# A change to a kernel

A Trainium2 kernel in Tile for eight cores. Each change is traced through the code before it is run; then its result is given, and at the end why.

## The inputs

From the reference program:

~~~python
D_MODEL = 1024
BATCH = 1
SEQ = 2048
DEPTH = 1
CTX_LEN = 256
GRID_W = 64
RET_HEADS = 4
RET_DK = 128
RET_DV = 128
RET_CHUNK = 128
RET_W = RET_HEADS * RET_DV
RET_SCALE = RET_DK ** -0.5
ATT_HEADS = 8
ATT_KV_HEADS = 2
ATT_GROUP = ATT_HEADS // ATT_KV_HEADS
ATT_HD = 64
ATT_W = ATT_HEADS * ATT_HD
ATT_SCALE = ATT_HD ** -0.5
Q_BLOCK = 128
MIX_W = RET_W + ATT_W
D_FF = 4 * D_MODEL
ROPE_BASE = 10000.0
EPS = 1e-6
RQ_OFF = 0
RK_OFF = RQ_OFF + RET_HEADS * RET_DK
RV_OFF = RK_OFF + RET_HEADS * RET_DK
RG_OFF = RV_OFF + RET_W
AQ_OFF = RG_OFF + RET_W
AK_OFF = AQ_OFF + ATT_W
AV_OFF = AK_OFF + ATT_KV_HEADS * ATT_HD
D_IN = AV_OFF + ATT_KV_HEADS * ATT_HD
SPLIT_IDX = [RK_OFF, RV_OFF, RG_OFF, AQ_OFF, AK_OFF, AV_OFF]
kernel_name = "hybrid_retention_gqa_dit_layer"
_drawn_inputs = setup_float32
def setup_float32(seed: int = 0) -> dict:
    key = jax.random.key(0)
    ks = jax.random.split(key, 17)
    f32 = jnp.float32
    nrm = lambda k, shape, s: jax.random.normal(k, shape, f32) * s
    base_rate = -(5.0 + jnp.arange(RET_HEADS, dtype=f32)) * np.float32(np.log(2.0))
    return {
        "x": nrm(ks[0], (BATCH, SEQ, D_MODEL), 1.0),
        "c": nrm(ks[1], (BATCH, D_MODEL), 1.0),
        "ctx": nrm(ks[2], (BATCH, CTX_LEN, D_MODEL), 1.0),
        "c_ctx": nrm(ks[3], (D_MODEL,), 1.0),
        "w_mod": nrm(ks[4], (DEPTH, D_MODEL, 6 * D_MODEL), 0.01),
        "b_mod": nrm(ks[5], (DEPTH, 6 * D_MODEL), 0.02),
        "norm1_g": 1.0 + nrm(ks[6], (DEPTH, D_MODEL), 0.02),
        "norm2_g": 1.0 + nrm(ks[7], (DEPTH, D_MODEL), 0.02),
        "w_in": nrm(ks[8], (DEPTH, D_MODEL, D_IN), D_MODEL ** -0.5),
        "w_out": nrm(ks[9], (DEPTH, MIX_W, D_MODEL), MIX_W ** -0.5),
        "ret_log_rate": base_rate[None, None, :] + nrm(ks[10], (DEPTH, 2, RET_HEADS), 0.05),
        "ret_gn_g": 1.0 + nrm(ks[11], (DEPTH, RET_W), 0.02),
        "q_norm_g": 1.0 + nrm(ks[12], (DEPTH, ATT_HD), 0.02),
        "k_norm_g": 1.0 + nrm(ks[13], (DEPTH, ATT_HD), 0.02),
        "w_ff1": nrm(ks[14], (DEPTH, D_MODEL, D_FF), D_MODEL ** -0.5),
        "w_ff2": nrm(ks[15], (DEPTH, D_FF, D_MODEL), D_FF ** -0.5),
        "final_norm_g": 1.0 + nrm(ks[16], (D_MODEL,), 0.02),
    }
def setup_float32(seed=0):
    import zlib
    import numpy as np
    out = dict(_drawn_inputs(seed))
    spreads = {}
    factors = {'ctx': 4.538,
     'c_ctx': 7.475,
     'norm1_g': 8.0,
     'norm2_g': 8.0,
     'ret_gn_g': 8.0,
     'q_norm_g': 8.0,
     'k_norm_g': 8.0,
     'final_norm_g': 2.86}
    for name, (base, spread) in spreads.items():
        noise = np.random.default_rng([zlib.crc32(name.encode()), seed]).standard_normal(out[name].shape)
        drawn = base * np.exp(spread * noise) if base else spread * noise
        out[name] = jnp.asarray(drawn.astype(out[name].dtype))
    for name, factor in factors.items():
        out[name] = (out[name] * factor).astype(out[name].dtype)
    return out
def setup_inputs():
    return {k: jnp.asarray(v).astype(jnp.bfloat16) for k, v in setup_float32(0).items()}
~~~

## The kernel

This version passes the check below. Parts that the changes do not touch are left out, as marked.

~~~python
import ml_dtypes
import numpy as np
import concourse.bass as bass
from concourse.libnrt import PhysicalAddress, get_dma_mask_from_physical, logical_to_physical_core_id
import concourse.tile as tile
from concourse import mybir
F = mybir.dt.float32
B = mybir.dt.bfloat16
AF = mybir.ActivationFunctionType
ALU = mybir.AluOpType
AX = mybir.AxisListType
GROUPS = [list(range(8))]
D = 1024
# ... lines 14 to 17 left out
def bc(ap, dim, n):
    shape = list(ap.shape)
    shape[dim] = n
    return ap.broadcast_to(shape)
# ... lines 22 to 29 left out
def _tables():
# ... lines 31 to 39 left out
    rope = np.concatenate(
# ... lines 41 to 44 left out
    ctxpos = np.stack([255 - pos, pos], -1).astype(f32)
# ... lines 46 to 54 left out
    reln = np.maximum(j + 128 - i, 0).astype(f32)
    const = np.concatenate([wpos.reshape(128, 4), qpos.reshape(128, 512), relp, reln], -1
    ).astype(ml_dtypes.bfloat16)
    return rope, ctxpos, const
def kernel(tc, ins, outs):
    nc = tc.nc
    rope_np, ctxpos_np, const_np = _tables()
# ... lines 62 to 68 stand in the diff
    class InOrder:
        def __init__(self, eng):
            self.eng, self.on, self.last = eng, False, None
        def put(self, m):
            if self.on and self.last is not None:
                tc.add_manual_dep(m.ins, self.last.ins.name, ORDER, reason="order")
            self.last = m
            return m
        def __getattr__(self, name):
            f = getattr(self.eng, name)
            if name not in ORDERED:
                return f
# ... lines 81 to 87 stand in the diff
    sb = es.enter_context(tc.tile_pool(name="sb", bufs=1))
    ph = es.enter_context(tc.tile_pool(name="ph", bufs=1))
    ps = es.enter_context(tc.tile_pool(name="ps", bufs=1, space=bass.MemoryType.PSUM))
    dr = es.enter_context(tc.tile_pool(name="dr", bufs=1, space=bass.MemoryType.DRAM))
    def T(shape, dt, name, tag=None, bufs=1):
        return sb.tile(shape, dt, name=name, tag=tag or name, bufs=bufs)
    class Region:
        def __init__(self, pool, base):
            self.pool, self.top, self.at, self.turn = pool, base, {}, {}
        def __call__(self, shape, dt, name, tag=None, bufs=1, size=None):
            tag = tag or name
            if tag not in self.at:
                n = size or int(np.prod(shape[1:])) * (4 if dt == F else 2)
                n = (n + 31) // 32 * 32
                self.at[tag] = [self.top + i * n for i in range(bufs)]
                self.top += n * bufs
                self.turn[tag] = 0
            o = self.at[tag][self.turn[tag] % len(self.at[tag])]
            self.turn[tag] += 1
            return self.pool.tile(list(shape), dt, name=f"{name}_{self.turn[tag]}", tag=f"{tag}_{name}_{self.turn[tag]}", bufs=1, offset=o)
    EARLY_BYTES = 43232
    TE = Region(ph, 0)
    TA = Region(ph, EARLY_BYTES)
    def PA(dt=F, shape=(128, 2, 512)):
        return ps.tile(list(shape), dt, name="pa", tag="pa", bufs=2)
    def PB(dt=F, shape=(128, 512)):
        return ps.tile(list(shape), dt, name="pb", tag="pb", bufs=2)
    turn = {"n": 0, "both": True}
    def PC(dt=F, shape=(128, 512)):
# ... lines 117 to 126 stand in the diff
    def soon(f):
        if stepping[0]:
            waiting.append(f)
        else:
            f()
    cc_in = TE([128, 2], B, "cc_in")
    sp.dma_start(out=cc_in[:, 0:1], in_=ins["c"][:, :].rearrange("o p -> p o"))
    sp.dma_start(out=cc_in[:, 1:2], in_=ins["c_ctx"][:].unsqueeze(1))
    wm = [TE([128, 2048], B, f"wm{i}", tag="wm", bufs=2) for i in range(3)]
    bulk(wm[0][:], ins["w_mod"][0, :, 0:2048])
    x = T([128, 2, D], B, "x")
    for t in range(2):
        bulk(x[:, t, :], ins["x"][0, t * 128:(t + 1) * 128, :])
    cx = TE([32, D], B, "cx", tag="rb", size=4096)
    act.dma_start(out=cx[:], in_=ins["ctx"][0])
    rows = TE([64, 128], B, "rows")
# ... lines 143 to 151 stand in the diff
    pool.dma_start(out=gk[:], in_=bc(ins["k_norm_g"][:, :], 0, 128))
    gq = TE([128, 64], B, "gq")
    pool.dma_start(out=gq[:], in_=bc(ins["q_norm_g"][:, :], 0, 128))
    rope = TE([128, 2, 256], F, "rope")
    ctxpos = TE([128, 2], F, "ctxpos")
    rate_o = TE([128, 1], B, "rate_o")
    const = TE([128, 1028], B, "const")
    wpos = const[:, 0:4].rearrange("p (t d) -> p t d", t=2)
    qpos = const[:, 4:516].rearrange("p (d i) -> p d i", d=2)
# ... lines 161 to 183 stand in the diff
        load_win(0, 512)
        load_win(1536, 2048)
    gn = TE([128, 512], B, "gn")
    fg = T([128, D], B, "fg")
    ident = T([128, 128], B, "ident")
    pool.memset(ident[:], 0.0)
    pool.affine_select(out=ident[:], in_=ident[:], compare_op=ALU.not_equal, fill=1.0, base=0, pattern=[[-1, 128]], channel_multiplier=1)
# ... lines 191 to 197 left out
    pool.tensor_scalar(ident_s[:], ident[:], RET_SCALE, None, op0=ALU.mult)
    one = T([128, 1], F, "one")
    vec.memset(one[:], 1.0)
    def rstd(dst, ss, scale):
        act.activation(dst, ss, AF.Ln, scale=scale, bias=eps[0:dst.shape[0], :])
        act.activation(dst, dst, AF.Exp, scale=-0.5)
    KA = [TA([128, 18, 128], B, f"ka{g}") for g in range(2)]
# ... lines 205 to 223 stand in the diff
    with tc.collective(replica_groups=GROUPS, shared_outs=[mod1g[:]], sems=1) as cc:
# ... lines 225 to 239 stand in the diff
    xn = TE([128, 2, D], B, "xn", tag="ra")
    cxn = TE([32, D], B, "cxn", tag="q2", size=4096)
    for t in range(2):
        vec.tensor_scalar(xn[:, t, :], x[:, t, :], rs1[:, t:t + 1], None, op0=ALU.mult)
    vec.tensor_scalar(cxn[:], cx[:], rs1[0:32, 2:3], None, op0=ALU.mult)
    bt_ps = PC()
# ... lines 246 to 275 stand in the diff
    def after_h(ins_, which):
        tc.add_manual_dep(ins_.ins, h_last[which].ins.name, ORDER, reason="later")
    rC, rS = rope[:, :, 0:128], rope[:, :, 128:256]
    aC, aS = arope[:, :, 0:64], arope[:, :, 64:128]
    gqs = TE([128, 64], F, "gqs")
    pool.tensor_scalar(gqs[:], gq[:], ATT_SCALE, None, op0=ALU.mult)
# ... lines 282 to 287 left out
    for (cd, sd, g) in ((kC, kS, gkf), (qC, qS, gqs)):
        pool.tensor_tensor(cd[:], aC, bc(g[:].unsqueeze(1), 1, 2), op=ALU.mult)
        for hf in range(2):
            pool.tensor_tensor(sd[:, :, hf * 32:hf * 32 + 32], aS[:, :, hf * 32:hf * 32 + 32],
                               bc(g[:, 32 - hf * 32:64 - hf * 32].unsqueeze(1), 1, 2), op=ALU.mult)
    def proj(c0, n, dst_view):
        for t in range(2):
            for k in range(8):
                pe.matmul(dst_view(t), hT[:, k, t * 128:(t + 1) * 128], w_in[:, k, c0:c0 + n], start=(k == 0), stop=(k == 7))
    def proj_ctx(c0, n, dst):
        for k in range(8):
            pe.matmul(dst, hT[:, k, 256:288], w_in[:, k, c0:c0 + n], start=(k == 0), stop=(k == 7))
    kvp = PA()
    proj(2560, 256, lambda t: kvp[:, t, 0:256])
    ckv = PB()
    proj_ctx(2560, 256, ckv[0:32, 0:256])
    snd = TA([128, 548], B, "snd")
# ... lines 305 to 307 left out
    sqk = TE([128, 3, 128], F, "sqk", tag="ra")
# ... lines 309 to 312 left out
    vec.tensor_reduce(ssk[:], sqk[:].rearrange("p t (h d) -> p (t h) d", h=2), axis=AX.X, op=ALU.add)
# ... lines 314 to 316 left out
    k1 = TE([128, 2, 2, 64], F, "k1", tag="rb")
    k2 = TE([128, 2, 2, 64], F, "k2", tag="q2")
    vec.tensor_tensor(k1[:], kview, bc(kC[:].unsqueeze(2), 2, 2), op=ALU.mult)
    for hf in range(2):
        vec.tensor_tensor(k2[:, :, :, hf * 32:hf * 32 + 32], kview[:, :, :, 32 - hf * 32:64 - hf * 32],
                          bc(kS[:, :, hf * 32:hf * 32 + 32].unsqueeze(2), 2, 2), op=ALU.mult)
    vec.tensor_tensor(k1[:], k1[:], k2[:], op=ALU.add)
    kr = TE([128, 2, 2, 64], B, "kr")
    vec.tensor_tensor(kr[:], k1[:], bc(rsk[:, 0:2, :].unsqueeze(3), 3, 64), op=ALU.mult)
    kc1 = TE([32, 2, 64], F, "kc1")
    vec.tensor_tensor(kc1[:], ckv[0:32, 0:128].rearrange("p (h d) -> p h d", h=2), bc(gkf[0:32, :].unsqueeze(1), 1, 2), op=ALU.mult)
    kcr = TE([32, 2, 64], B, "kcr")
    vec.tensor_tensor(kcr[:], kc1[:], bc(rsk[0:32, 2, :].unsqueeze(2), 2, 64), op=ALU.mult)
    for t in range(2):
        act.activation(snd[:, 256 + 130 * t:386 + 130 * t].rearrange("p (g c) -> p g c", g=2)[:, :, 0:64],
                       kvp[:, t, 128:256].rearrange("p (g c) -> p g c", g=2), AF.Copy)
    act.activation(vcs[:].rearrange("p (g c) -> p g c", g=2)[:, :, 0:64],
                   ckv[0:32, 128:256].rearrange("p (g c) -> p g c", g=2), AF.Copy)
    kt_ps = PC(B, (128, 288))
    for t in range(2):
        pe.transpose(kt_ps[:, t * 128:(t + 1) * 128], kr[:, t].rearrange("p h d -> p (h d)"), ident[:])
# ... lines 338 to 342 left out
    with tc.collective(replica_groups=GROUPS, shared_outs=[kvg[:], vcg[:]], sems=2) as cc:
        i1 = cc.remote_dma_broadcast_einops(kvg[:], snd[:], remote_sem=cc.sems[0], repeat="R p f -> S p R f")
        i2 = cc.remote_dma_broadcast_einops(vcg[:], vcs[:], remote_sem=cc.sems[1], repeat="R (j p) c -> S (R p) j c", sizes=dict(j=2))
        cc.wait_inc(cc.sems[0], i1, acquire=[kvg[:]])
        cc.wait_inc(cc.sems[1], i2, acquire=[vcg[:]])
# ... lines 348 to 386 left out
    def q_rope(t, eng):
# ... lines 388 to 391 left out
        if eng is pool:
            act.activation(f[:].rearrange("p h d -> p (h d)"), aqp[:, t], AF.Copy)
            src = f[:]
        else:
            src = aqp[:, t].rearrange("p (h d) -> p h d", h=8)
# ... lines 397 to 402 left out
    def q_pairs(t):
        tp = PC(B, (128, 4, 128))
# ... lines 405 to 416 left out
    def rope_ret(eng, src, e, b, dst):
        first = None
        for t in range(2):
            for hf in range(2):
                m = eng.tensor_tensor(b[:, t, :, hf * 64:hf * 64 + 64], src[:, t, :, 64 - hf * 64:128 - hf * 64],
                                  bc(rS[:, t, hf * 64:hf * 64 + 64].unsqueeze(1), 1, 4), op=ALU.mult)
                first = first or m
            eng.tensor_tensor(e[:, t], src[:, t], bc(rC[:, t].unsqueeze(1), 1, 4), op=ALU.mult)
            eng.tensor_tensor(dst[:, t], e[:, t], b[:, t], op=ALU.add)
        return first
    def tr_ret(src, dst, hp):
        tp = PC(B, (128, 2, 256))
        for hh in range(2):
            for t in range(2):
                pe.transpose(tp[:, hh, t * 128:(t + 1) * 128], src[:, t, hp * 2 + hh, :], ident[:])
        soon(lambda: act.activation(dst[:, hp * 2:hp * 2 + 2, :], tp[:], AF.Copy))
    rkp = PA()
    proj(512, 512, lambda t: rkp[:, t, :])
    rk = TA([128, 2, 4, 128], B, "rk")
    rks = TE([128, 2, 4, 128], F, "rks", tag="rb")
    rkb = TE([128, 2, 4, 128], F, "rkb", tag="q2")
    rope_ret(vec, rkp[:].rearrange("p t (h d) -> p t h d", h=4), rks, rkb, rk)
    crp = PB(F, (128, 2, 128))
    for v_ in range(2):
        for k in range(8):
            for h in range(4):
                c0 = 512 + 512 * v_ + 128 * h
                pe.matmul(crp[32 * h:32 * h + 32, v_, :], hT[:, k, 256:288], w_in[:, k, c0:c0 + 128],
                          start=(v_ == 0 and k == 0), stop=(k == 7), skip_group_check=True)
    crk = TE([128, 128], B, "crk")
    act.activation(crk[:], crp[:, 0, :], AF.Copy, scale=RET_SCALE)
# ... lines 448 to 450 left out
    rvp = PA()
    proj(1024, 512, lambda t: rvp[:, t, :])
    rv = TA([128, 2, 4, 128], B, "rv")
    act.activation(rv[:].rearrange("p t h d -> p t (h d)"), rvp[:], AF.Copy)
    m2s = T([128, 32], F, "m2s")
    A2 = T([128, 8], F, "A2")
    m2 = PC()
    for ch in range(32):
        pe.matmul(m2[:, ch:ch + 1], wm[1 + ch // 16][:, ch % 16 * 128:(ch % 16 + 1) * 128], cact[:, 0:1], start=True, stop=True)
# ... lines 460 to 462 left out
    with tc.collective(replica_groups=GROUPS, shared_outs=[mod2g[:]], sems=1) as cc:
        inc = cc.remote_dma_broadcast_einops(mod2g[:], mod2[:], remote_sem=cc.sems[0], repeat="R p f -> S p R f")
        cc.wait_inc(cc.sems[0], inc, acquire=[mod2g[:]])
    vec.tensor_reduce(m2s[:], mod2g[:].rearrange("p r f -> p f r"), axis=AX.X, op=ALU.add)
    vec.tensor_tensor(m2s[:], m2s[:], bT[:, 16:48], op=ALU.add)
    vec.tensor_scalar(A2[:], m2s[:, 16:24], 1.0, None, op0=ALU.add)
    vec.tensor_tensor(A2[:], A2[:], bT[:, 56:64], op=ALU.mult)
    g16 = T([128, 2, 8], B, "g16")
    for gi in range(2):
        vec.tensor_copy(g16[:, gi, :], m2s[:, 24 * gi:24 * gi + 8])
    rvw = T([128, 2, 4, 2, 128], B, "rvw", tag="x2")
    for d_ in range(2):
        pool.tensor_tensor(rvw[:, 1, :, d_, :], rv[:, 1], bc(wdecb[:, 1, d_, :].unsqueeze(2), 2, 128), op=ALU.mult)
    for h in range(4):
        for d_ in range(2):
            act.activation(rvw[:, 0, h, d_, :], rv[:, 0, h, :], AF.Copy, scale=wdecs[:, 0, d_, h:h + 1])
    q_rope(1, pool)
    w_out = T([128, 8, D], B, "w_out", tag="w_out")
    wo_src = ins["w_out"][0].rearrange("(k p) n -> p k n", p=128)
# ... lines 482 to 487 stand in the diff
        n0 = len(chain)
        for i in range(8):
            bulk(w1["a"][:, :, i * 256:(i + 1) * 256], w1_src[:, :, i * 256:(i + 1) * 256])
        tc.add_manual_dep(chain[n0].ins, scan_of["last"].ins.name, SYNC, reason="pace")
    def load_w1b():
        w1["b"] = ph.tile([128, 8, 2048], B, name="w1b", tag="w1b", bufs=1, offset=0)
        for i in range(8):
            bulk(w1["b"][:, :, i * 256:(i + 1) * 256], w1_src[:, :, 2048 + i * 256:2048 + (i + 1) * 256])
# ... lines 496 to 507 left out
    def scan_chunk(n_):
        u, c = n_ // 5, n_ % 5
        t, i = u // 4, u % 4
        if c == 0:
            mx_of[u] = TA([128, 2, 5], F, "mx", bufs=3)
        n = 512 if c < 4 else 256
        S = PA()
# ... lines 515 to 522 left out
    def scan_end(u):
# ... lines 524 to 526 left out
        tp = PB(B, (128, 2, 128))
        for g in range(2):
            pe.transpose(tp[0:65, g, :], qav[:, g], ident[:])
        act.activation(QA_of[u][0:65], tp[0:65], AF.Copy)
    def soft_bank(u, b):
        QA = QA_of[u]
        ST = PB(F, (128, 2, 2, 128))
# ... lines 534 to 536 left out
        P = TA([128, 2, 2, 128], B, "P", tag="P", bufs=4)
# ... lines 538 to 546 left out
    def soft_end(u):
        t, i = u // 4, u % 4
        O = O_of[0][:, u % 3]
        rl = TA([128, 2], F, "rl", tag="rl", bufs=2)
        vec.reciprocal(rl[:], O[:, :, 64:65].rearrange("p a b -> p (a b)"))
        vec.tensor_tensor(mix[t][:, 512:1024].rearrange("p (k i d) -> p i k d", k=2, i=4)[:, i], O[:, :, 0:64],
                          bc(rl[:].unsqueeze(2), 2, 64), op=ALU.mult)
    pend, O_of = [], []
    def flush():
        u, b = pend.pop(0)
        soft_pv(u, b)
        if b == 8:
            soft_end(u)
    ssend = T([128, 8, 2, 128], B, "ssend", tag="tmp")
    srecv = TA([128, 8, 2, 128], B, "srecv")
    def state_mm(h):
        sp_ps = PB(F, (128, 2, 2, 128))
        for t in range(2):
            pe.matmul(sp_ps[:, 0], rk[:, t, h, :], rvw[:, t, h], start=(t == 0), stop=(t == 1))
        pe.matmul(sp_ps[:, 1], crk[32 * h:32 * h + 32, :], crvw[32 * h:32 * h + 32], start=False, stop=True, skip_group_check=True)
        for d_ in range(2):
            scan_of["sent"] = act.activation(ssend[:, d_ * 4 + h], sp_ps[:, :, d_, :], AF.Copy)
    def state_send():
        with tc.collective(replica_groups=GROUPS, shared_outs=[srecv[:]], sems=1) as cc:
# ... lines 571 to 576 stand in the diff
    late_ps = {}
    def late_proj(what, t, k0, k1):
        c0 = 0 if what == "q" else 1536
        if k0 == 0:
            late_ps[what, t] = PC()
        rp = late_ps[what, t]
        for k in range(k0, k1):
            pe.matmul(rp[:], hT[:, k, t * 128:(t + 1) * 128], w_in[:, k, c0:c0 + 512], start=(k == 0), stop=(k == 7))
        if k1 == 8:
            if what == "q":
                act.activation(rqs[:, t].rearrange("p h d -> p (h d)"), rp[:], AF.Copy)
            else:
                vec.tensor_scalar(gate[t][:], rp[:], -80.0, None, op0=ALU.max)
# ... lines 590 to 596 stand in the diff
        else:
            sg = sg_of[t]
            act.activation(sg[:], sg[:], AF.Exp, scale=-1.0)
            pool.tensor_tensor(sg[:], sg[:], gate[t][:], op=ALU.mult)
            pool.tensor_tensor(gate[t][:], sg[:], gn[:], op=ALU.mult)
# ... lines 602 to 625 stand in the diff
    sT = TA([128, 4, 2, 256], B, "sT")
    def head_scores(h):
        sc = PC(F, (128, 2, 256))
        for jt in range(2):
            pe.matmul(sc[:, jt, :], rkT[:, h, jt * 128:(jt + 1) * 128], rqT[:, h, :], start=(jt == 0), stop=True, skip_group_check=True)
        vec.tensor_tensor(sT[:, h], sc[:], Dm[:, h, :].rearrange("p (j i) -> p j i", j=2), op=ALU.mult)
    qd_of = {}
    def q_decay(d_):
        if d_ == 0:
            qd_of[0] = TA([128, 2, 4, 256], B, "qd", tag="srecv")
        qd = qd_of[0]
        pool.tensor_tensor(qd[:, d_], rqT[:], dqs[d_][:], op=ALU.mult)
# ... lines 638 to 644 stand in the diff
            qd = qd_of[0]
            for h in range(4):
                for jt in range(2):
                    pe.matmul(ro[:, h, :], sT[:, h, jt, t * 128:(t + 1) * 128], rv[:, jt, h, :], start=(h == 0 and jt == 0), stop=False, skip_group_check=True)
                for d_ in range(2):
                    pe.matmul(ro[:, h, :], qd[:, d_, h, t * 128:(t + 1) * 128], frecv[:, d_ * 4 + h, :], start=False, stop=(d_ == 1), skip_group_check=True)
            for h in range(4):
                vec.bn_stats(st_[:, h, :], ro[:, h, :])
# ... lines 653 to 655 left out
        ro, mv = ro_of[t]
        if part == 1:
            rg_ = TA([128, 4], F, "rg_", tag="rg_", bufs=2)
            nb_ = TA([128, 4], F, "nb_", tag="nb_", bufs=2)
            ro_of[t, 1] = rg_, nb_
            act.activation(rg_[:], mv[:, :, 1:2].rearrange("p a b -> p (a b)"), AF.Ln, bias=eps[:])
            act.activation(rg_[:], rg_[:], AF.Exp, scale=-0.5)
# ... lines 663 to 665 left out
        if part == 2:
            ro_of[t, 2] = TA([128, 4, 128], B, "rn", tag="rq")
        rn = ro_of[t, 2]
        for h in (2 * part - 4, 2 * part - 3):
            act.activation(rn[:, h, :], ro[:, h, :], AF.Identity, scale=rg_[:, h:h + 1], bias=nb_[:, h:h + 1])
        if part == 3:
# ... lines 672 to 674 left out
    op_ = [None, None]
    h2T = [T([128, 8, 128], B, "h2T0"), None]
# ... lines 677 to 679 left out
    xn2 = x
    def out_a(t):
        mixT[t] = T([128, 8, 128], B, f"mixT{t}", tag="mixT" if t else "mixT0")
        mp = PC(B, (128, 8, 128))
        for k in range(8):
            pe.transpose(mp[:, k, :], mix[t][:, k * 128:(k + 1) * 128], ident[:])
        vec.tensor_copy(mixT[t][:], mp[:])
    def out_b(t, hf, bank, k0=0, k1=8):
        if k0 == 0:
            if hf == 0:
                x2[t] = T([128, D], F, f"x2_{t}", tag="x2" if t else "tmp")
            op_[t] = bank()
        op = op_[t]
        for k in range(k0, k1):
            pe.matmul(op[:], mixT[t][:, k, :], w_out[:, k, hf * 512:(hf + 1) * 512], start=(k == 0), stop=(k == 7))
        if k1 == 8:
            sl = slice(hf * 512, hf * 512 + 512)
            vec.tensor_tensor(x2[t][:, sl], op[:], gb[:, 0, sl], op=ALU.mult)
            vec.tensor_tensor(x2[t][:, sl], x2[t][:, sl], x[:, t, sl], op=ALU.add)
    def out_c(t, part):
        if part < 2:
            sl = slice(part * 512, part * 512 + 512)
            act.activation(junk[:, sl], x2[t][:, sl], AF.Square, accum_out=sh2[:, 2 * t + part:2 * t + part + 1])
            return
        if part == 2:
            vec.tensor_tensor(ss2[:, t:t + 1], sh2[:, 2 * t:2 * t + 1], sh2[:, 2 * t + 1:2 * t + 2], op=ALU.add)
            rstd(rs2[:, t:t + 1], ss2[:, t:t + 1], 1.0 / D)
            vec.tensor_scalar(xn2[:, t, :], x2[t][:], rs2[:, t:t + 1], None, op0=ALU.mult)
# ... lines 708 to 719 stand in the diff
    aT = [None, None]
    ff_ps = {}
    def ffn1(t, q4, bank, u0=0, u1=4):
        if q4 == 0 and u0 == 0:
            aT[t] = T([128, 32, 128], B, "aT1", tag="w_out") if t else ph.tile([128, 32, 128], B, name="aT0", tag="aT0", bufs=1, offset=32768)
        if u0 == 0:
            ff_ps[t] = bank(F, (128, 4, 128))
        fp = ff_ps[t]
        for u in range(u0, u1):
            f = q4 * 4 + u
            for k in range(8):
                pe.matmul(fp[:, u, :], w1["a" if f < 16 else "b"][:, k, f % 16 * 128:(f % 16 + 1) * 128], h2T[t][:, k, :],
                          start=(u == 0 and k == 0), stop=(k == 7), skip_group_check=True)
# ... lines 733 to 741 stand in the diff
        def spread():
            act.activation(grow[:], g_ps[0:16, 0:128], AF.Copy)
            sp.dma_start(out=gdr[:], in_=grow[:])
            sp.dma_start(out=gb[:].rearrange("p a d -> p (a d)"), in_=bc(gdr[:].rearrange("a d -> (a d)").unsqueeze(0), 0, 128))
            load_w1a()
        soon(spread)
# ... lines 748 to 754 stand in the diff
    late_proj("q", 0, 0, 4)
    scan_chunk(2)
    for h in range(4):
        state_mm(h)
    state_send()
    key_copy(0)
    late_proj("q", 0, 4, 8)
    scan_chunk(3)
    late_proj("q", 1, 0, 3)
    scan_chunk(4)
    key_copy(1)
    late_proj("q", 1, 3, 6)
# ... lines 767 to 813 stand in the diff
        soft_bank(u, b)
# ... lines 815 to 822 stand in the diff
        if b == 7 and u < 7:
            scan_end(u + 1)
        for f in fill.pop(st, []):
            f()
    stepping[0] = False
    while waiting:
# ... lines 829 to 851 stand in the diff
    for i in range(8):
        bulk(w2a[:, 2 * i:2 * i + 2, :], w2_src[:, 2 * i:2 * i + 2, :])
    turn["both"] = True
    for q4 in range(8):
        ffn1(1, q4, PB)
    for i in range(8):
        bulk(w2b[:, 2 * i:2 * i + 2, :], w2_src[:, 16 + 2 * i:18 + 2 * i, :])
# ... lines 859 to 862 left out
    def gather(n_, src):
        dst = yg[n_]
        with tc.collective(replica_groups=GROUPS, shared_outs=[dst[:]], sems=1, stream=f"rows{n_}") as cc:
            for arm in tc.SwitchCoreId([mybir.EngineType.Pool], n=128):
# ... lines 867 to 869 left out
                if r:
                    pa_ = PhysicalAddress.from_phys(to, node_id=arm.node_id_4)
                    cc.remote_dma(dst[:, r], src, remote_sem=cc.sems[0], pid=pa_.pnc, routing_id=pa_.rid,
                                  dma_engine_mask=get_dma_mask_from_physical(arm.pa.phys, to))
                else:
                    cc.wait_entry_barrier(synchronizes=[dst[:]])
                    n = sum(get_dma_mask_from_physical(logical_to_physical_core_id(chip + q, arm.node_id_4), to).bit_count() for q in range(1, 8))
                    cc.wait_inc(cc.sems[0], n, acquire=[dst[:]])
# ... lines 878 to 881 left out
    fo = PA()
# ... lines 883 to 888 left out
    for hf in range(2):
        sl = slice(hf * 512, hf * 512 + 512)
        vec.tensor_tensor(tmp[:, sl], fo[:, hf, :], gb[:, 1, sl], op=ALU.mult)
        vec.tensor_tensor(x2[0][:, sl], tmp[:, sl], x2[0][:, sl], op=ALU.add)
        act.activation(junk[:, sl], x2[0][:, sl], AF.Square, accum_out=sq[:, hf:hf + 1])
    vec.tensor_tensor(ss3[:], sq[:, 0:1], sq[:, 1:2], op=ALU.add)
    rstd(rs3[:], ss3[:], 1.0 / D)
    vec.scalar_tensor_tensor(y0[:], x2[0][:], rs3[:], fg[:], op0=ALU.mult, op1=ALU.mult)
    gather(0, y0[:])
    sp.dma_start(out=out_v[0, :, 0], in_=y0[:])
    act.dma_start(out=out_v[0, :, 1:4], in_=yg[0][:, 1:4])
    sp.dma_start(out=out_v[0, :, 4:8], in_=yg[0][:, 4:8])
    out_h = out[0].rearrange("(r t q p) (h c) -> t q h p r c", t=2, q=2, p=64, h=2)
    pairs = T([128, 128], F, "pairs")
    for hf in range(2):
        vec.tensor_tensor(pairs[:, hf * 64:hf * 64 + 64], ident[:, 0:64], ident[:, 64:128], op=ALU.add)
# ... lines 905 to 907 left out
    for hf in range(2):
# ... lines 909 to 911 left out
        pool.tensor_copy(rows2[pr, 1, :], fg[pr, cs])
        for q in range(2):
            sp.dma_start(out=x2p[pr, q, :], in_=x2[1][q * 64:q * 64 + 64, cs])
    fos = [PB() for _ in range(2)]
    def piece_mm(q, f0, f1):
        for f in range(f0, f1):
            for hf in range(2):
                m = pe.matmul(fos[q][hf * 64:hf * 64 + 64, :], aT[1][:, f, q * 64:q * 64 + 64],
                              (w2a if f < 16 else w2b)[:, f % 16, hf * 512:(hf + 1) * 512], start=(f == 0), stop=(f == 31), skip_group_check=True)
        return m
    def piece_out(q, after):
# ... lines 923 to 926 left out
        vec.tensor_tensor(x2p[:, q, :], tq[:], x2p[:, q, :], op=ALU.add)
        act.activation(junk[:, 0:512], x2p[:, q, :], AF.Square, accum_out=sq[:])
        sps = PC()
        m = pe.matmul(sps[:, 0:1], pairs[:], sq[:], start=True, stop=True)
        tc.add_manual_dep(m.ins, after.ins.name, ORDER, reason="order")
        rstd(rq_[:], sps[:, 0:1], 1.0 / D)
        vec.scalar_tensor_tensor(yp[:, q, :], x2p[:, q, :], rq_[:], rows2[:, 1, :], op0=ALU.mult, op1=ALU.mult)
        gather(1 + q, yp[:, q, :])
        for hf in range(2):
            pr = slice(hf * 64, hf * 64 + 64)
            e_ = sp if hf else act
# ... lines 938 to 946 stand in the diff
    es.close()
~~~

## The check

Each version is built for the chip and then run in the instruction-level simulator with its race detector on. The run must end, and the outputs must be finite and agree with the reference within bounds. A version can fail by a data race, a semaphore race, a deadlock, NaN or inf, wrong values, a read of memory that it has not written, or a refusal by the build. The simulator fills memory that was never written with NaN and refuses most reads of bytes that still belong to an earlier tile. Tile gives a tile its slot at its first write; tiles of one tag take their slots in the order in which the code first writes them, while other ready work may be reordered; a deadlock over slots is found when the kernel is built.

## Change 1, to the kernel above

~~~diff
--- before.py
+++ after.py
@@ -62,7 +62,7 @@
     rope_d = nc.inline_tensor(rope_np, name="rope_tab")
     ctxpos_d = nc.inline_tensor(ctxpos_np, name="ctxpos_tab")
     const_d = nc.inline_tensor(const_np, name="const_tab")
-    pool, sp = nc.gpsimd, nc.sync
+    sp = nc.sync
     out = outs[0]
     ORDER = mybir.DependencyInfo(mybir.DependencyClass.NoSync, mybir.DependencyReason.DATA)
     SYNC = mybir.DependencyInfo(mybir.DependencyClass.Sync, mybir.DependencyReason.DATA)
@@ -81,7 +81,7 @@
             return lambda *a, **k: self.put(f(*a, **k))
     ORDERED = {"matmul", "transpose", "activation", "tensor_tensor", "tensor_scalar", "tensor_reduce", "tensor_copy",
                "scalar_tensor_tensor", "reciprocal", "bn_stats", "bn_aggr"}
-    pe, act, vec = InOrder(nc.tensor), InOrder(nc.scalar), InOrder(nc.vector)
+    pe, act, vec, pool = InOrder(nc.tensor), InOrder(nc.scalar), InOrder(nc.vector), InOrder(nc.gpsimd)
     act.preload_act_table_set("natural_log_exp_and_others")
     from contextlib import ExitStack
     es = ExitStack()
@@ -117,10 +117,16 @@
         turn["n"] += 1
         tag = "po" if turn["both"] and turn["n"] % 2 else "pm"
         return ps.tile(list(shape), dt, name=tag, tag=tag, bufs=1)
+    halves = []
+    def PAh(dt=F, shape=(128, 512)):
+        if not halves:
+            two = PA(dt, (128, 2) + tuple(shape[1:]))
+            halves.extend([two[:, 0], two[:, 1]])
+        return halves.pop(0)
     chain = []
-    def bulk(dst, src):
+    def bulk(dst, src, pace=True):
         d = sp.dma_start(out=dst, in_=src)
-        if len(chain) >= 3:
+        if pace and len(chain) >= 3:
             tc.add_manual_dep(d.ins, chain[-3].ins.name, SYNC, reason="pace")
         chain.append(d)
     waiting, stepping = [], [False]
@@ -143,9 +149,6 @@
     act.dma_start(out=rows[0:48, :], in_=ins["b_mod"][0].rearrange("(c p) -> c p", p=128))
     act.dma_start(out=rows[48:56, :], in_=ins["norm1_g"][0].rearrange("(c p) -> c p", p=128))
     act.dma_start(out=rows[56:64, :], in_=ins["norm2_g"][0].rearrange("(c p) -> c p", p=128))
-    arope = TE([128, 2, 128], F, "arope")
-    apid = act.partition_id()
-    act.dma_start(out=arope[:], in_=rope_d[bass.ds(apid * 256, 256), 256:384].rearrange("(t p) f -> p t f", p=128))
     rate = T([128, 8], B, "rate")
     pool.dma_start(out=rate[:], in_=bc(ins["ret_log_rate"][:, :, :].rearrange("o d h -> o (d h)"), 0, 128))
     gk = TE([128, 64], B, "gk")
@@ -161,23 +164,30 @@
     relp, reln = const[:, 516:772], const[:, 772:1028]
     w_in = T([128, 8, 2816], B, "w_in", tag="w_in")
     win_src = ins["w_in"][0].rearrange("(k p) n -> p k n", p=128)
+    bulk(w_in[:, :, 2560:2816], win_src[:, :, 2560:2816], pace=False)
+    arope = TE([128, 2, 128], F, "arope")
+    apid = sp.partition_id()
+    sp.dma_start(out=arope[:], in_=rope_d[bass.ds(apid * 256, 256), 256:384].rearrange("(t p) f -> p t f", p=128))
+    bulk(w_in[:, :, 2048:2304], win_src[:, :, 2048:2304], pace=False)
     def load_win(a, b):
         m = (a + b) // 2
         bulk(w_in[:, :, a:m], win_src[:, :, a:m])
         bulk(w_in[:, :, m:b], win_src[:, :, m:b])
     def later_loads(after):
+        def small(eng_dma):
+            tc.add_manual_dep(eng_dma.ins, after.ins.name, SYNC, reason="pace")
         n0 = len(chain)
-        bulk(w_in[:, :, 2560:2816], win_src[:, :, 2560:2816])
-        tc.add_manual_dep(chain[n0].ins, after.ins.name, SYNC, reason="pace")
-        pid = sp.partition_id()
-        rl_dma = sp.dma_start(out=rope[:], in_=rope_d[bass.ds(pid * 256, 256), 0:256].rearrange("(t p) f -> p t f", p=128))
-        tc.add_manual_dep(rl_dma.ins, after.ins.name, SYNC, reason="pace")
-        load_win(2048, 2560)
+        bulk(w_in[:, :, 2304:2560], win_src[:, :, 2304:2560], pace=False)
+        small(chain[n0])
+        bulk(w_in[:, :, 512:768], win_src[:, :, 512:768], pace=False)
+        small(chain[n0 + 1])
+        pid = apid
         for g in range(4):
-            sp.dma_start(out=ctxpos[32 * g:32 * g + 32, :], in_=ctxpos_d[bass.ds(pid * 32, 32), :])
-        sp.dma_start(out=rate_o[:], in_=bc(ins["ret_log_rate"][:, :, :].rearrange("o d h -> (o d h)")[bass.ds(pid, 1)].unsqueeze(0), 0, 128))
-        sp.dma_start(out=const[:], in_=const_d[:])
-        load_win(512, 1024)
+            small(sp.dma_start(out=ctxpos[32 * g:32 * g + 32, :], in_=ctxpos_d[bass.ds(pid * 32, 32), :]))
+        small(sp.dma_start(out=rate_o[:], in_=bc(ins["ret_log_rate"][:, :, :].rearrange("o d h -> (o d h)")[bass.ds(pid, 1)].unsqueeze(0), 0, 128)))
+        small(sp.dma_start(out=const[:], in_=const_d[:]))
+        bulk(w_in[:, :, 768:1024], win_src[:, :, 768:1024])
+        small(sp.dma_start(out=rope[:], in_=rope_d[bass.ds(pid * 256, 256), 0:256].rearrange("(t p) f -> p t f", p=128)))
         load_win(1024, 1536)
         bulk(wm[1][:], ins["w_mod"][0, :, 2048:4096])
         bulk(wm[2][:], ins["w_mod"][0, :, 4096:6144])
@@ -205,19 +215,22 @@
     QAs = [TA([128, 2, 128], B, f"QA{i}") for i in range(3)]
     warm = TA([128, 512], B, "warm", tag="gate0")
     vec.memset(warm[:], 0.0)
-    wps = PB()
-    def keep_warm(n):
+    wps = PA()[:, 0]
+    def keep_warm(n, after=None):
         for i in range(n):
-            pe.matmul(wps[:, 0:256], warm[:, 0:128], warm[:, 0:256], start=True, stop=True)
+            m = pe.matmul(wps[:, 0:256], warm[:, 0:128], warm[:, 0:256], start=True, stop=True)
+            if after is not None:
+                tc.add_manual_dep(m.ins, after.ins.name, ORDER, reason="order")
     ce = TE([128, 2], F, "ce")
     act.activation(ce[:], cc_in[:], AF.Exp, scale=-1.0)
     vec.tensor_scalar(ce[:], ce[:], 1.0, 1e38, op0=ALU.add, op1=ALU.min)
     vec.reciprocal(ce[:], ce[:])
     cact = TE([128, 2], B, "cact")
-    vec.tensor_tensor(cact[:], ce[:], cc_in[:], op=ALU.mult)
+    c_end = vec.tensor_tensor(cact[:], ce[:], cc_in[:], op=ALU.mult)
+    keep_warm(20)
     m1 = PC()
     for ch in range(16):
-        pe.matmul(m1[:, 2 * ch:2 * ch + 2], wm[0][:, ch * 128:(ch + 1) * 128], cact[:], start=True, stop=True)
+        m1_end = pe.matmul(m1[:, 2 * ch:2 * ch + 2], wm[0][:, ch * 128:(ch + 1) * 128], cact[:], start=True, stop=True)
     mod1 = T([128, 32], F, "mod1")
     ev1 = vec.tensor_copy(mod1[:], m1[:, 0:32])
     mod1g = T([128, 8, 32], F, "mod1g")
@@ -225,15 +238,14 @@
         inc = cc.remote_dma_broadcast_einops(mod1g[:], mod1[:], remote_sem=cc.sems[0], repeat="R p f -> S p R f")
         cc.wait_inc(cc.sems[0], inc, acquire=[mod1g[:]])
     later_loads(ev1)
-    pool.dma_start(out=gn[:], in_=bc(ins["ret_gn_g"][:, :], 0, 128))
-    pool.dma_start(out=fg[:], in_=bc(ins["final_norm_g"][:].unsqueeze(0), 0, 128))
     junk = T([128, D], B, "junk")
     ssx = T([128, 3], F, "ssx")
     vec.memset(ssx[:], 1.0)
     for t in range(2):
         act.activation(junk[:], x[:, t, :], AF.Square, accum_out=ssx[:, t:t + 1])
     cx2 = TE([32, D], F, "cx2", tag="q2", size=4096)
-    vec.tensor_tensor(cx2[:], cx[:], cx[:], op=ALU.mult)
+    m = vec.tensor_tensor(cx2[:], cx[:], cx[:], op=ALU.mult)
+    tc.add_manual_dep(m.ins, c_end.ins.name, ORDER, reason="later")
     vec.tensor_reduce(ssx[0:32, 2:3], cx2[:], axis=AX.X, op=ALU.add)
     rs1 = T([128, 3], F, "rs1")
     rstd(rs1[:], ssx[:], 1.0 / D)
@@ -246,30 +258,30 @@
     pe.matmul(bt_ps[:, 0:64], rows[:], ident[0:64, 0:64], start=True, stop=True)
     bT = T([128, 64], F, "bT")
     vec.tensor_copy(bT[:], bt_ps[:, 0:64])
-    keep_warm(24)
-    xt_ps = PA(B, (128, 8, 256))
+    vec.tensor_scalar(bT[:, 8:16], bT[:, 8:16], 1.0, None, op0=ALU.add)
+    keep_warm(14, m1_end)
+    xt_ps = [PB(B, (128, 4, 256)) for _ in range(2)]
     for k in range(8):
         for t in range(2):
-            pe.transpose(xt_ps[:, k, t * 128:(t + 1) * 128], xn[:, t, k * 128:(k + 1) * 128], ident[:])
+            pe.transpose(xt_ps[k % 2][:, k // 2, t * 128:(t + 1) * 128], xn[:, t, k * 128:(k + 1) * 128], ident[:])
     cxt_ps = PC(B, (128, 8, 32))
     for k in range(8):
-        pe.transpose(cxt_ps[:, k, :], cxn[:, k * 128:(k + 1) * 128], ident[0:32, 0:32])
-    keep_warm(30)
+        m = pe.transpose(cxt_ps[:, k, :], cxn[:, k * 128:(k + 1) * 128], ident[0:32, 0:32])
+    keep_warm(12, m)
     m1s = T([128, 16, 2], F, "m1s")
     m1r = vec.tensor_reduce(m1s[:].rearrange("p a b -> p (a b)"), mod1g[:].rearrange("p r f -> p f r"), axis=AX.X, op=ALU.add)
     vec.tensor_tensor(m1s[:], m1s[:], bc(bT[:, 0:16].unsqueeze(2), 2, 2), op=ALU.add)
     for ms in ([pool.memset(KA[g][64:128, :, :], 1.0) for g in range(2)] + [pool.memset(QAs[i][64:128], 0.0) for i in range(3)]):
         tc.add_manual_dep(ms.ins, m1r.ins.name, SYNC, reason="later")
     A1 = T([128, 8, 2], F, "A1")
-    vec.tensor_scalar(A1[:], m1s[:, 8:16, :], 1.0, None, op0=ALU.add)
-    vec.tensor_tensor(A1[:], A1[:], bc(bT[:, 48:56].unsqueeze(2), 2, 2), op=ALU.mult)
+    vec.tensor_tensor(A1[:], m1s[:, 8:16, :], bc(bT[:, 48:56].unsqueeze(2), 2, 2), op=ALU.mult)
     hT = T([128, 8, 288], B, "hT", tag="hT")
     h_last = {}
     for k in range(8):
         if k % 2 == 0:
-            h_last["v"] = vec.tensor_scalar(hT[:, k, 0:256], xt_ps[:, k, :], A1[:, k, 0:1], m1s[:, k, 0:1], op0=ALU.mult, op1=ALU.add)
+            h_last["v"] = vec.tensor_scalar(hT[:, k, 0:256], xt_ps[k % 2][:, k // 2, :], A1[:, k, 0:1], m1s[:, k, 0:1], op0=ALU.mult, op1=ALU.add)
         else:
-            h_last["a"] = act.activation(hT[:, k, 0:256], xt_ps[:, k, :], AF.Identity, scale=A1[:, k, 0:1], bias=m1s[:, k, 0:1])
+            h_last["a"] = act.activation(hT[:, k, 0:256], xt_ps[k % 2][:, k // 2, :], AF.Identity, scale=A1[:, k, 0:1], bias=m1s[:, k, 0:1])
     cxh = TE([128, 8, 32], F, "cxh")
     vec.tensor_tensor(cxh[:], cxt_ps[:], bc(A1[:, :, 1:2], 2, 32), op=ALU.mult)
     h_last["v"] = vec.tensor_tensor(hT[:, :, 256:288], cxh[:], bc(m1s[:, 0:8, 1:2], 2, 32), op=ALU.add)
@@ -482,6 +494,9 @@
     w1_src = ins["w_ff1"][0].rearrange("(k p) n -> p k n", p=128)
     for i in range(4):
         bulk(w_out[:, 2 * i:2 * i + 2, :], wo_src[:, 2 * i:2 * i + 2, :])
+    for dst, src in ((gn, bc(ins["ret_gn_g"][:, :], 0, 128)), (fg, bc(ins["final_norm_g"][:].unsqueeze(0), 0, 128))):
+        d = sp.dma_start(out=dst[:], in_=src)
+        tc.add_manual_dep(d.ins, chain[-3].ins.name, SYNC, reason="pace")
     w1 = {}
     def load_w1a():
         w1["a"] = T([128, 8, 2048], B, "w1a", tag="w_in")
@@ -571,6 +586,7 @@
             inc = cc.remote_dma_broadcast_einops(srecv[:].rearrange("p r a f -> p r (a f)"), ssend[:].rearrange("p r a f -> p r (a f)"),
                                                  remote_sem=cc.sems[0], rearrange="R p S f -> S p R f")
             cc.wait_inc(cc.sems[0], inc, acquire=[srecv[:]])
+            pool.put(cc.last_trigger)
     rqs = TE([128, 2, 4, 128], F, "rqs", tag="ra")
     rq = TA([128, 2, 4, 128], B, "rq")
     gate = [TA([128, 512], B, f"gate{t}") for t in range(2)]
@@ -590,7 +606,7 @@
     sg_of = {}
     def gate_act(t, part):
         if part == 0:
-            sg_of[t] = TE([128, 512], F, "sg", tag="rb", size=4096)
+            sg_of[t] = TA([128, 512], F, "sg", tag="rkT") if t else TE([128, 512], F, "sg", tag="rb", size=4096)
             act.activation(sg_of[t][:], gate[t][:], AF.Exp, scale=-1.0)
         elif part == 1:
             act.activation(sg_of[t][:], sg_of[t][:], AF.Ln, bias=one[:])
@@ -602,24 +618,25 @@
     scan_of = {}
     def state_scan(part):
         if part == 0:
-            stt = TE([128, 8, 128], F, "stt", tag="ra")
+            stt = TE([128, 8, 128], F, "stt", tag="wm")
             scan_of["stt"] = stt
-            scan_of["fsend"] = TA([128, 8, 128], B, "fsend", tag="rk")
-            for e in (vec, pool):
+            scan_of["fsend"] = TE([128, 8, 128], B, "fsend", tag="wm")
+            for e in (vec, act):
                 epid = e.partition_id()
                 scan_of[e] = e.snap(epid // 4, min_val=0, max_val=1)
             vec.tensor_reduce(stt[:, 0, :], srecv[:, :, 1, :].rearrange("p r f -> p f r"), axis=AX.X, op=ALU.add)
             return
         stt, fsend = scan_of["stt"], scan_of["fsend"]
         for i in (2 * part - 2, 2 * part - 1):
-            sl = {e: e.snap(scan_of[e] * (7 - 2 * i) + i, min_val=min(i, 7 - i), max_val=max(i, 7 - i)) for e in (vec, pool)}
-            scan_of["last"] = pool.tensor_copy(fsend[:, bass.ds(sl[pool], 1), :], stt[:, i:i + 1, :])
+            sl = {e: e.snap(scan_of[e] * (7 - 2 * i) + i, min_val=min(i, 7 - i), max_val=max(i, 7 - i)) for e in (vec, act)}
+            scan_of["last"] = act.activation(fsend[:, bass.ds(sl[act], 1), :], stt[:, i:i + 1, :], AF.Copy)
             if i < 7:
                 vec.scalar_tensor_tensor(stt[:, i + 1:i + 2, :], stt[:, i:i + 1, :], g256[:, 0:1], srecv[:, bass.ds(sl[vec], 1), 0, :], op0=ALU.mult, op1=ALU.add)
         if part == 4:
             with tc.collective(replica_groups=GROUPS, shared_outs=[frecv[:]], sems=1) as cc:
                 inc = cc.remote_dma_broadcast_einops(frecv[:], fsend[:], remote_sem=cc.sems[0], rearrange="R p S f -> S p R f")
                 cc.wait_inc(cc.sems[0], inc, acquire=[frecv[:]])
+                pool.put(cc.last_trigger)
     frecv = TA([128, 8, 128], B, "frecv")
     rqT = TA([128, 4, 256], B, "rqT")
     rkT = TA([128, 4, 256], B, "rkT")
@@ -638,7 +655,7 @@
     ro_of = {}
     def ret_out(t, part):
         if part == 0:
-            ro = PC(F, (128, 4, 128))
+            ro = PAh(F, (128, 4, 128)) if t else PC(F, (128, 4, 128))
             st_ = TA([128, 4, 6], F, "st_", tag="st_", bufs=2)
             mv = TA([128, 4, 2], F, "mv", tag="mv", bufs=2)
             ro_of[t] = ro, mv
@@ -708,12 +725,21 @@
             return
         if t:
             h2T[1] = T([128, 8, 128], B, "h2T1", tag="hT")
+        if t == 0:
+            if part == 3:
+                tp = PC(B, (128, 8, 128))
+                op_[0] = tp
+                for k in range(8):
+                    pe.transpose(tp[:, k, :], xn2[:, t, k * 128:(k + 1) * 128], ident[:])
+            for k in range(4 * part - 12, 4 * part - 8):
+                vec.tensor_scalar(h2T[t][:, k, :], op_[0][:, k, :], A2[:, k:k + 1], m2s[:, 8 + k:9 + k], op0=ALU.mult, op1=ALU.add)
+            return
         tps = [PC(B, (128, 4, 256)), PB(B, (128, 4, 256))]
         for k in range(8):
-            pe.transpose(tps[k // 4][:, k % 4, 0:128], xn2[:, t, k * 128:(k + 1) * 128], ident[:])
+            pe.transpose(tps[k % 2][:, k // 2, 0:128], xn2[:, t, k * 128:(k + 1) * 128], ident[:])
         for k in range(8):
-            src = tps[k // 4][:, k % 4, 0:128]
-            if k // 4 == 0:
+            src = tps[k % 2][:, k // 2, 0:128]
+            if k % 2 == 0:
                 vec.tensor_scalar(h2T[t][:, k, :], src, A2[:, k:k + 1], m2s[:, 8 + k:9 + k], op0=ALU.mult, op1=ALU.add)
             else:
                 act.activation(h2T[t][:, k, :], src, AF.Identity, scale=A2[:, k:k + 1], bias=m2s[:, 8 + k:9 + k])
@@ -733,9 +759,12 @@
         if u1 == 4:
             def square():
                 rl_ = T([128, 4, 128], B, "relu", tag="relu", bufs=2)
-                act.activation(rl_[:], fp[:], AF.Relu)
+                if t == 0:
+                    vec.tensor_scalar(rl_[:], fp[:], 0.0, None, op0=ALU.max)
+                else:
+                    act.activation(rl_[:], fp[:], AF.Relu)
                 (pool if t == 0 else vec).tensor_tensor(aT[t][:, q4 * 4:q4 * 4 + 4, :], rl_[:], rl_[:], op=ALU.mult)
-            soon(square)
+            square()
     def gate_rows():
         g_ps = PC(B, (128, 1024))
         pe.transpose(g_ps[0:16, 0:128], g16[:].rearrange("p a b -> p (a b)"), ident[:])
@@ -748,7 +777,7 @@
     grow = T([16, 128], B, "grow")
     gdr = dr.tile([16, 128], B, name="gdr")
     gb = T([128, 2, D], B, "gb")
-    pe.on = act.on = vec.on = True
+    pe.on = act.on = vec.on = pool.on = True
     LEAD = 9
     scan_chunk(0)
     scan_chunk(1)
@@ -767,47 +796,52 @@
     scan_chunk(5)
     late_proj("q", 1, 6, 8)
     rqb = TE([128, 2, 4, 128], F, "rqb", tag="q2")
-    tc.add_manual_dep(rope_ret(pool, rqs, rqs, rqb, rq).ins, scan_of["sent"].ins.name, SYNC, reason="send first")
+    rope_ret(pool, rqs, rqs, rqb, rq)
     scan_end(0)
     scan_chunk(6)
+    state_scan(0)
     turn["both"] = False
     late_proj("g", 0, 0, 4)
     scan_chunk(7)
+    state_scan(1)
+    state_scan(2)
     late_proj("g", 0, 4, 8)
     scan_chunk(8)
+    state_scan(3)
+    state_scan(4)
     O_of.append(ps.tile([128, 3, 2, 65], F, name="O_all", tag="po", bufs=1))
     fill = {}
     def at(step, f, *a):
         fill.setdefault(step, []).append(lambda: f(*a))
     for i_ in range(4):
-        at(i_, late_proj, "g", 1, 2 * i_, 2 * i_ + 2)
+        at(1 + i_, late_proj, "g", 1, 2 * i_, 2 * i_ + 2)
     for i_ in range(3):
-        at(1 + i_, gate_act, 0, i_)
-        at(10 + i_, gate_act, 1, i_)
-    for i_ in range(5):
-        at(2 + i_, state_scan, i_)
-    at(5, q_pairs, 1)
-    at(7, gate_rows)
+        at(2 + i_, gate_act, 0, i_)
+        at(59 + i_, gate_act, 1, i_)
+    at(6, q_pairs, 1)
+    at(8, gate_rows)
     for hp in range(2):
-        at(8 + 2 * hp, tr_ret, rk, rkT, hp)
-        at(13 + 2 * hp, tr_ret, rq, rqT, hp)
-        at(16 + hp, q_decay, hp)
+        at(10 + 3 * hp, tr_ret, rk, rkT, hp)
+        at(16 + 3 * hp, tr_ret, rq, rqT, hp)
+        at(20 + hp, q_decay, hp)
     for h in range(4):
-        at(17 + 2 * h, head_scores, h)
-    at(20, load_w1b)
-    for t in range(2):
-        at(27 + 6 * t, ret_out, t, 0)
-        for i_ in range(3):
-            at(30 + 6 * t + i_, ret_out, t, 1 + i_)
+        at(21 + 2 * h, head_scores, h)
+    at(22, load_w1b)
+    at(29, ret_out, 0, 0)
+    at(58, ret_out, 1, 0)
+    for i_ in range(3):
+        at(32 + i_, ret_out, 0, 1 + i_)
+        at(62 + i_, ret_out, 1, 1 + i_)
     at(39, out_a, 0)
     for hf in range(2):
         for i_ in range(2):
             at(41 + 3 * hf + i_, out_b, 0, hf, PC, 4 * i_, 4 * i_ + 4)
         at(44 + 3 * hf, out_c, 0, hf)
     at(48, out_c, 0, 2)
-    at(50, out_c, 0, 3)
+    at(51, out_c, 0, 3)
+    at(52, out_c, 0, 4)
     for q in range(16):
-        at(53 + q + q // 4, ffn1, 0, q // 4, PC, q % 4, q % 4 + 1)
+        at(54 + q + q // 8, ffn1, 0, q // 4, PAh if q >= 4 else PC, q % 4, q % 4 + 1)
     stepping[0] = True
     for st in range(72):
         u, b = st // 9, st % 9
@@ -815,8 +849,10 @@
         while waiting:
             waiting.pop(0)()
         pend.append((u, b))
-        if len(pend) > 2:
-            flush()
+        if b != 2:
+            for _ in range(2 if b == 3 else 1):
+                if len(pend) > 2:
+                    flush()
         n0, n1 = LEAD + st * 5 // 9, LEAD + (st + 1) * 5 // 9
         for n_ in range(n0, min(n1, 40)):
             scan_chunk(n_)
@@ -829,23 +865,23 @@
         waiting.pop(0)()
     assert not fill
     flush()
-    ffn1(0, 4, PC, 0, 2)
+    ffn1(0, 4, PAh, 0, 2)
     flush()
-    ffn1(0, 4, PC, 2, 4)
+    ffn1(0, 4, PAh, 2, 4)
     turn["both"] = True
-    ffn1(0, 5, PC, 0, 2)
+    ffn1(0, 5, PAh, 0, 2)
     out_a(1)
-    ffn1(0, 5, PC, 2, 4)
+    ffn1(0, 5, PAh, 2, 4)
     out_b(1, 0, PB)
     out_c(1, 0)
     out_b(1, 1, PB)
-    ffn1(0, 6, PC)
+    ffn1(0, 6, PAh)
     out_c(1, 1)
     out_c(1, 2)
-    ffn1(0, 7, PC, 0, 2)
+    ffn1(0, 7, PAh, 0, 2)
     out_c(1, 3)
-    ffn1(0, 7, PC, 2, 4)
-    act.on = vec.on = False
+    ffn1(0, 7, PAh, 2, 4)
+    act.on = vec.on = pool.on = False
     w2_src = ins["w_ff2"][0].rearrange("(k p) n -> p k n", p=128)
     w2a = ph.tile([128, 16, D], B, name="w2a", tag="w2a", bufs=1, offset=EARLY_BYTES)
     w2b = T([128, 16, D], B, "w2b", tag="w_in")
@@ -938,9 +974,9 @@
             e_.dma_start(out=out_h[1, q, hf, :, 0], in_=yp[pr, q, :])
             e_.dma_start(out=out_h[1, q, hf, :, 1:8], in_=yg[1 + q][pr, 1:8])
     piece_mm(0, 0, 32)
-    mid = piece_mm(1, 0, 16)
+    mid = piece_mm(1, 0, 24)
     piece_out(0, mid)
-    end = piece_mm(1, 16, 32)
+    end = piece_mm(1, 24, 32)
     piece_out(1, end)
     print("regions", TE.top, TA.top)
     assert TE.top <= EARLY_BYTES
~~~

### Trace

1. Hunks in order.
 - `pool` becomes an `InOrder` wrapper.
 - `PAh` hands out halves of a "pa" tile; `bulk` gains `pace`.
 - `arope`, `gn` and `fg` move to the sp queue; `w_in` pieces and small tables change place on it.
 - `wps` moves from "pb" to "pa", `xt_ps` from "pa" to two "pb" tiles.
 - `bT[:, 8:16]` takes the +1 that A1 had.
 - `pool.put(cc.last_trigger)` appears twice.
 - `sg` of t=1 goes to tag "rkT"; `stt` and `fsend` go to "wm"; the fsend copy moves from pool to act.
 - `ret_out(1)` and later `ffn1(0)` use `PAh`; `out_c(0)` is split into parts 3 and 4.
 - `square` runs at once, on vec for t=0.
 - The step table, the flush rule and the piece split move.

2. Names. `pool` is used first in `pool.dma_start(out=rate[:]...`, after the wrapper line. `dma_start`, `memset` and `affine_select` are not in `ORDERED`, so they pass through. `if eng is pool` compares the same wrapper that `q_rope(1, pool)` passes. `pid = apid` is an sp value and every user is an sp DMA.

3. Are all w_in columns still loaded? The pieces are 2560-2816, 2048-2304, 2304-2560, 512-768, 768-1024, 1024-1536, 0-512, 1536-2048: all 2816. `chain[n0 + 1]` is the second bulk of `later_loads`. `pace=False` drops only pacing; the matmuls still depend on the tile's writes.

4. The A1 value. m1s gets `bT[:, 0:16]`, with 8:16 now raised by 1, and A1 = m1s[8:16] * bT[48:56]. That is the same (1+scale)*gain. The other printed bT reads are 16:48 and 56:64. The vec write precedes the m1s add in code and is tracked.

5. Early PSUM. `wps` is one bank of a two-bank "pa" slot. `xt_ps` is two tiles of 4*256*2 = 2048 bytes, one bank each; even k is read by vec, odd k by act, so each engine has its own bank. Index `k // 2` runs 0,0,1,1,..,3,3 within 4. The printed last use of wps is `keep_warm(12, m)`, before kvp. Whether left-out lines call `keep_warm` again cannot be seen. The manual dependencies point to earlier PE instructions.

6. TE offsets, since w1b sits at 0 and aT0 at 32768. cc_in 0-32, wm to 8224, rb to 12320, rows to 12576, gk to 12704, gq to 12832, rope to 14880, ctxpos to 14912, rate_o to 14944, const to 17024, arope to 18048, gn 18048-19072. The total is unchanged by moving arope, and stt and fsend open no new tag.

7. stt and fsend. Tag "wm" had three turns, so stt takes turn 3, slot 1 (4128-8224), and fsend turn 4, slot 0. stt needs 8*128*4 = 4096 bytes, exactly one slot; fsend needs 2048. Slot 1 held wm[1] and slot 0 held wm[2]; both were last read by the 32 m2 matmuls, emitted before `state_scan(0)`. No access of the old tile comes after the new first write.

8. State scan by hand. With side 0, i=0 gives index 0 and i=7 index 7; with side 1, `7 - 2*i + i` gives 7 and 0. Parts 1 to 4 cover i = 0..7, so all eight fsend blocks are written. act has its own snapped register, vec its own. The output is bf16 in SBUF, legal for ScalarE, and the slice `1:1+128` shapes agree. `scan_of["last"]` is set before `load_w1a` at step 9.

9. Pool order. The first send needs ssend from act; rope_ret on pool is emitted after it and needs rqs from act. `state_scan(4)` is emitted later still. Each edge runs backwards in code order, so the pool chain and the collectives form no ring. The exact object `cc.last_trigger` is a builder matter not printed. The removed "send first" dependency is covered by the put.

10. Could a slot wait on a later instruction? `gate_act(1, 2)` now runs at step 61 and reads `gn[:]`, at 18048. `load_w1b` at step 22 claims 0-32768, so w1b's first DMA must await a read emitted 39 steps later. Who depends on w1b in between? `ffn1(0)` with q4 0..3 has f < 16 and reads w1a; f >= 16 begins after the loop at `ffn1(0, 4, PAh, 0, 2)`. No sp DMA is emitted between step 22 and the loop's end. The operands of `gate_act(1, 2)` at step 61 are gate[1], sg and gn only. The DMA is late, but no ring closes.

11. The same question for aT0, whose first write is pool's square at step 57, before the pool read of gn in pool order. aT0 covers 32768-40960; gn ends at 19072. Had gn lain there, pool order would deadlock; the offsets miss it.

12. `sg` of t=1: 512*4 = 2048 bytes in tag rkT of 4*256*2 = 2048. rkT's last reader is `head_scores` at step 27; sg's first write is at 59.

13. PAh pairing. Step 58: fill holds ret_out first, so ro takes half 0 and ffn q4=1 (54+4) half 1. q4=2 at 63 opens the other slot; q4=3 at 67 takes its half. After the loop 4 and 5 share, 6 and 7 share. The list ends empty before `fo = PA()`. Scan chunks end at st=55 (9+56*5//9 = 40). ro is last read at step 64, before q4=4 claims that slot. Each half is 4*128*4 = 2048 bytes, one bank, so `start` of ro clears no ffn bits: the Trainium skill, on PSUM, limits the clear to one 2 KiB bank.

14. "pm" bank along the steps: late g1 1-4, q_pairs 6, gate_rows 8, tr_ret 10, 13, 16, 19, scores 21-27, ro 29-34, out_a 39, out_b 41-42 and 44-45, h2T transposes 51 read through 52, ffn q4=0 54-57. No two overlap. In out_c part 3 writes k 0..3 and part 4 k 4..7 of h2T0, from the same tp. Square is at step 57, after both.

15. Flush. At b=2 pend reaches 3; at b=3 it is 4 and two leave, so 2 remain. P has 4 buffers and at most 4 live when the b=3 tile is written. Then `(u-1, 8)` still leaves at b=1, ahead of `(u, 0)`.

16. The vec relu reads one PSUM fp32 tensor with immediate 0.0 and writes SBUF, legal. The last fill step is 54+15+1 = 70, below 72. `piece_mm(1, 0, 24)` and `(24, 32)` still cover f 0..31 with one start and one stop. gn and fg are loaded before their reads.

17. Weighing. The riskiest new access is the late read of gn under w1b; it closes because `w1["a" if f < 16 else "b"]` keeps w1b unread until the loop is done. Left-out calls and the trigger object remain a modest doubt. The forecast is a pass, with deadlock as the runner-up.

Verdict before the run: it passes the check (chance of passing: 76 in 100).

### Result

The version passed the check.

## Why change 1 passed

A near version deadlocked:

~~~text
concourse.bass_interp.DeadlockException: Deadlock detected!
Tile w1a_1023 (needed by I-1025, InstDMACopy from kernel.py::128) is waiting for a slot of tag 'w_in' of pool 'sb' (bufs=1); all of that tag's slots are held by w_in_132.
Tile fsend_2_826 (needed by I-841, InstActivation from kernel.py::81) is waiting for a slot of tag 'rk_fsend_2' of pool 'ph' (bufs=1); live tiles on the bytes of that tag's free slots: rk_1_533.
Tile pb_892 (needed by I-893, InstMatmult from kernel.py::81) is waiting for a slot of tag 'pb' (without tag= or offset=, a tile's tag is its name) of pool 'ps' (bufs=2); all of that tag's slots are held by pb_870, pb_877.
[cut]
~~~

From that version to this one:

~~~diff
--- before.py
+++ after.py
@@ -621,5 +621,5 @@
             stt = TE([128, 8, 128], F, "stt", tag="wm")
             scan_of["stt"] = stt
-            scan_of["fsend"] = TA([128, 8, 128], B, "fsend", tag="rk")
+            scan_of["fsend"] = TE([128, 8, 128], B, "fsend", tag="wm")
             for e in (vec, act):
                 epid = e.partition_id()
~~~

The weakest place is the first write of `fsend`, now `act.activation(fsend[:, bass.ds(sl[act], 1), :], ...)` in `state_scan(1)`, which the changed order runs before the 72-step loop. The bytes it takes must by then have no reader that comes later.

`TE([128, 8, 128], B, "fsend", tag="wm")` keeps it right. `wm` has two 4096-byte slots and three turns used; `stt` is turn 3 (slot 1) and `fsend` turn 4 (slot 0, last held by `wm[2]`). The last readers, the 32 `m2` matmuls, are emitted earlier, so neither write waits on later work.

The near version used `TA(..., tag="rk")`. `rk` is still read by `tr_ret` at steps 10 and 13. The message says `fsend_2_826`, needed by activation I-841, waits with `rk_1_533` live on its bytes. ScalarE activations are chained in order while `act.on` is set, so every later activation up to `act.on = vec.on = pool.on = False` stands behind I-841. The PE is chained too: the `rk` transposes stand behind matmul I-893, which waits for a `pb` slot held by `pb_870` and `pb_877`. Those banks are likely emptied by activations behind I-841, which closes the ring; those lines are left out and the message is cut. `w1a` waiting on `w_in` is likely a consequence.

The rule, from the code and the message: an ordered engine's write must not take bytes whose release needs work queued behind it.

On a chip. No chip run of this version is shown, and a pass in the simulator leaves that open.

The trace in hindsight. The forecast was right. Step 7 decided it: turns 3 and 4, slots 1 and 0, and "No access of the old tile comes after the new first write", which is exactly what the near version breaks. Step 17 ranked the late `gn` read as the riskiest access instead, and the trace never followed the ScalarE order through the `fsend` wait.

Step 8 is false in "the slice `1:1+128` shapes agree": no such slice is printed. The operands are `stt[:, i:i + 1, :]` and `bass.ds(sl[act], 1)`, each one block of 128. Step 1 is also wrong in "on vec for t=0": only the relu inside `square` moved to vec, and its multiply stays on pool for t=0, as step 11 has it.

The pass settles the doubt over `cc.last_trigger` and over unseen `keep_warm` calls for the build and the simulator only. Steps 5 and 9 rested on these.

To carry over. When a tile's first write moves earlier onto an engine kept in program order, list the last readers of the tile whose bytes it reuses, and check that none is emitted after that write, where it could depend on work queued behind it.
